# A change to a kernel

A Trainium2 kernel in Tile. Each change is traced through the code before it is run; then its result is given, and at the end why.

## The inputs

From the reference program:

~~~python
D_MODEL = 1024
BATCH = 1
SEQ = 1024
DEPTH = 1
DEC_BATCH = 8
DEC_SEQ = 4
PAST_LEN = 4096
PAGE_SIZE = 128
ATTN_WIDTH = D_MODEL // 2
HEAD_DIM = 64
N_HEADS = ATTN_WIDTH // HEAD_DIM
N_KV_HEADS = 2
GROUP = N_HEADS // N_KV_HEADS
KV_WIDTH = N_KV_HEADS * HEAD_DIM
WINDOW = 128
POOL_WIDTH = D_MODEL - ATTN_WIDTH
POOL_WINDOWS = (2, 4, 8, 16)
N_POOL_GROUPS = len(POOL_WINDOWS)
POOL_GROUP_WIDTH = POOL_WIDTH // N_POOL_GROUPS
POOL_STATE = max(POOL_WINDOWS) - 1
IN_WIDTH = ATTN_WIDTH + 2 * KV_WIDTH + POOL_WIDTH
MIX_WIDTH = ATTN_WIDTH + POOL_WIDTH
D_FF = ((8 * D_MODEL + 3 * 256 - 1) // (3 * 256)) * 256
PLE_DIM = 256
EPS = 1e-6
kernel_name = "hymba_pool_swa_sink_decoder_step"
_drawn_inputs = setup_inputs
def setup_inputs(seed: int = 0) -> dict:
    key = jax.random.key(seed)
    ks = jax.random.split(key, 24)
    f32 = jnp.float32
    def nrm(k, shape, scale):
        return jax.random.normal(k, shape, f32) * scale
    def gain(k, shape):
        return 1.0 + 0.1 * jax.random.normal(k, shape, f32)
    return {
        "x_prompt": nrm(ks[0], (BATCH, SEQ, D_MODEL), 1.0),
        "x_sample": nrm(ks[1], (DEC_BATCH, DEC_SEQ, D_MODEL), 1.0),
        "p_prompt": nrm(ks[2], (DEPTH, BATCH, SEQ, PLE_DIM), 1.0),
        "p_sample": nrm(ks[3], (DEPTH, DEC_BATCH, DEC_SEQ, PLE_DIM), 1.0),
        "cache_k": nrm(ks[4], (DEPTH, DEC_BATCH, WINDOW, N_KV_HEADS, HEAD_DIM), 1.0),
        "cache_v": nrm(ks[5], (DEPTH, DEC_BATCH, WINDOW, N_KV_HEADS, HEAD_DIM), 1.0),
        "state_pool": nrm(ks[6], (DEPTH, DEC_BATCH, POOL_STATE, POOL_WIDTH), 1.0),
        "norm_mix_pre": gain(ks[7], (DEPTH, D_MODEL)),
        "norm_mix_post": gain(ks[8], (DEPTH, D_MODEL)),
        "norm_ffn_pre": gain(ks[9], (DEPTH, D_MODEL)),
        "norm_ffn_post": gain(ks[10], (DEPTH, D_MODEL)),
        "w_in": nrm(ks[11], (DEPTH, D_MODEL, IN_WIDTH), D_MODEL ** -0.5),
        "w_out": nrm(ks[12], (DEPTH, MIX_WIDTH, D_MODEL), MIX_WIDTH ** -0.5),
        "attn_sinks": nrm(ks[13], (DEPTH, N_HEADS), 0.5),
        "w_pool": nrm(ks[14], (DEPTH, N_POOL_GROUPS, POOL_GROUP_WIDTH, POOL_GROUP_WIDTH), POOL_GROUP_WIDTH ** -0.5),
        "pool_scale": gain(ks[15], (DEPTH, POOL_WIDTH)),
        "w_gate": nrm(ks[16], (DEPTH, D_MODEL, D_FF), D_MODEL ** -0.5),
        "w_up": nrm(ks[17], (DEPTH, D_MODEL, D_FF), D_MODEL ** -0.5),
        "w_down": nrm(ks[18], (DEPTH, D_FF, D_MODEL), D_FF ** -0.5),
        "w_ple": nrm(ks[19], (DEPTH, PLE_DIM, D_MODEL), PLE_DIM ** -0.5),
        "w_ple_gate": nrm(ks[20], (DEPTH, D_MODEL, D_MODEL), D_MODEL ** -0.5),
    }
def setup_inputs(seed=0):
    import zlib
    import numpy as np
    out = dict(_drawn_inputs(seed))
    spreads = {}
    factors = {'attn_sinks': 8.0}
    for name, (base, spread) in spreads.items():
        noise = np.random.default_rng([zlib.crc32(name.encode()), seed]).standard_normal(out[name].shape)
        drawn = base * np.exp(spread * noise) if base else spread * noise
        out[name] = __import__('jax').numpy.asarray(drawn.astype(out[name].dtype))
    for name, factor in factors.items():
        out[name] = (out[name] * factor).astype(out[name].dtype)
    return out
~~~

## The kernel

This version passes the check below. Parts that the changes do not touch are left out, as marked.

~~~python
from contextlib import ExitStack
import numpy as np
import concourse.bass as bass
import concourse.tile as tile
from concourse import mybir
from concourse._compat import with_exitstack
from concourse.masks import make_identity
F32 = mybir.dt.float32
F32R = mybir.dt.float32r
AF = mybir.ActivationFunctionType
ALU = mybir.AluOpType
AX = mybir.AxisListType
NOSYNC = mybir.DependencyInfo(mybir.DependencyClass.NoSync, mybir.DependencyReason.DATA)
P = 128
D = 1024
KC = D // P
SEQ = 1024
NDEC, DSEQ = 8, 4
T = SEQ + NDEC * DSEQ
G = 3
N = T // G
NS = (N,) * G
OFF = tuple(N * g for g in range(G + 1))
NX = N
TB = 3
WIN = 128
NB = SEQ // WIN
PW = (2, 4, 8, 16)
PST = 15
FFC = 22
SLAB = 2
NSLAB = FFC // SLAB
QN = T // 4
HN = 2 * QN
PITCH = 320
PIECE = 160
PARTS = {0: ((1, 0, 0, 352),), 1: ((0, 352, 0, 176), (1, 352, 176, 176)), 2: ((0, 0, 0, 352),)}
FIRST = 14
LOOK = 4
PLE = 256
EPS = 1e-6
NEG = -1.0e30
UPRE = 16
UEXT = PST + DSEQ
ULEN = UPRE + SEQ + NDEC * UEXT
W_PAIRS = 4
W_RAW = 3
ROWS = 11
WARM = 9
A_SLOTS = 28
@with_exitstack
def trunk_kernel(
    ctx: ExitStack,
    tc: tile.TileContext,
    x,
    p,
    w_in,
    w_out_a,
    w_out_b,
    w_pool,
    w_gu,
    w_dn,
    w_pg,
    w_ple,
    gains,
    pscale,
    sink_p,
    sink_d,
    masks,
    dmask,
    pfix,
    ck,
    cv,
    st,
    y_o,
    kp_o,
    vp_o,
    pp_o,
    ks_o,
    vs_o,
    vn_o,
    ps_o,
):
    nc = tc.nc
    te, ve, se, ge = nc.tensor, nc.vector, nc.scalar, nc.gpsimd
    cpool = ctx.enter_context(tc.tile_pool(name="cpool", bufs=1))
    wpool = ctx.enter_context(tc.tile_pool(name="wpool", bufs=1))
    apool = ctx.enter_context(tc.tile_pool(name="apool", bufs=1))
    spool = ctx.enter_context(tc.tile_pool(name="spool", bufs=2))
    singles = ExitStack()
    psum = [singles.enter_context(tc.tile_pool(name="psum", bufs=8, space=bass.MemoryType.PSUM))]
    dpool = ctx.enter_context(tc.tile_pool(name="dpool", bufs=1, space=bass.MemoryType.DRAM))
    cnt = [0]
    def nm(s):
        cnt[0] += 1
        return f"{s}{cnt[0]}"
    def act_tile(shape, dt=F32, s="a"):
        return apool.tile(shape, dt, tag="a", bufs=A_SLOTS, name=nm(s))
    def half(g, dt=F32, s="h"):
        return act_tile([P, 4, NS[g]], dt, s)
    pinned = [False]
    def mt(out, src):
        ins = te.transpose(out, src, ident)
        if pinned[0]:
            tc.keep_in_program_order(ins)
    def mm(*args, **kw):
        ins = te.matmul(*args, **kw)
        if pinned[0]:
            tc.keep_in_program_order(ins)
    early = []
    def pair():
        if early:
            return early.pop(0)
        return psum[0].tile([P, 2, 512], F32, tag="p", name=nm("b"))
    def bank():
        return psum[0].tile([P, 512], F32, tag="b", name=nm("b"))
    def tmp(n, s="t", dt=F32):
        return spool.tile([P, n], dt, tag="row", bufs=ROWS, name=nm(s), padded_shape=[P, HN])
    def row(s="r"):
        return tmp(HN, s).rearrange("p (i n) -> p i n", n=QN)
    def runs(dt=F32, s="f"):
        return act_tile([P, 4, PITCH], dt, s)[:, :, :QN]
    def by_chunk(a):
        return a.rearrange("p (c i) n -> p c i n", i=2)
    def const(shape, src=None, s="c", dt=F32):
        t = cpool.tile(shape, dt, name=nm(s))
        if src is not None:
            nc.scalar.dma_start(t, src)
        return t
    gn = const([P, 4, KC])
    xr = {(0, 0): half(0, s="xr")}
    for dst, src in ((xr[0, 0][:, 0, :], x[:, 0, OFF[0] : OFF[1]]), (gn, gains)):
        tc.keep_in_program_order(nc.scalar.dma_start(dst, src))
    psc, skp, skd = const([P, 4]), const([P, 8]), const([P, 2])
    ident = const([P, P])
    make_identity(nc, ident)
    ones = const([P, P])
    ge.memset(ones, 1.0)
    mean_r = const([P, P], dt=F32R)
    ge.tensor_scalar(mean_r, ones, 1.0 / D, None, op0=ALU.mult)
    epst = const([P, 1])
    ge.memset(epst, EPS)
    plan = []
    fixed = [False]
    kept = [False]
    def keep(ins):
        if kept[0]:
            tc.keep_in_program_order(ins)
        return ins
    def fix(ins):
        if fixed[0]:
            tc.keep_in_program_order(ins)
    def split(hi, lo, src, alone=False):
        fix(ve.tensor_copy(hi, src) if alone else se.copy(hi, src))
        fix(ve.tensor_tensor(lo, src, hi.bitcast(F32), op=ALU.subtract))
    raws, pairs = {}, {}
    in_a = set()
    queued = []
    def queue(ins):
        if queued and queued[0] is not None:
            tc.add_manual_dep(ins.ins, queued[0], NOSYNC, reason="order of loads")
        if queued:
            queued[0] = ins.ins.name
    def w_load(j):
        if j >= len(plan) or j in raws:
            return
        src, shape = plan[j]
        t = act_tile(shape) if j in in_a else wpool.tile(shape, F32, tag="wr", bufs=W_RAW, name=nm("wr"))
        queue(keep(nc.sync.dma_start(t, src)))
        raws[j] = t
    def w_tile(shape, s):
        return wpool.tile(shape, F32R, tag="wp", bufs=2 * W_PAIRS, name=nm(s))
    def w_split(j, home=None):
        if j >= len(plan) or j in pairs:
            return
        w_load(j)
        shape = plan[j][1]
        hi, lo = (home(shape, F32R) if home else w_tile(shape, s) for s in ("wh", "wl"))
        split(hi, lo, raws[j])
        pairs[j] = (hi, lo)
    def weights(j, ahead=W_PAIRS - 1):
        for i in range(j, j + ahead + 1):
            w_split(i)
            w_load(i + 1)
        return pairs[j]
    def add_plan(src, shape):
        plan.append((src, shape))
        return len(plan) - 1
    U0 = [add_plan(w_in[6 + c], [P, KC, P]) for c in range(4)]
    WK = add_plan(w_in[0], [P, KC, P])
    WV = add_plan(w_in[1], [P, KC, P])
    WQ = [add_plan(w_in[2 + c], [P, KC, P]) for c in range(4)]
    WOP = [add_plan(w_out_a[1, j], [P, 4, 256]) for j in range(2)]
    WOA, WO = [], []
    for _ in range(2):
        WOA.append([add_plan(w_out_a[0, j], [P, 4, 256]) for j in range(2)])
        WO.append([None] * 4 + [add_plan(w_out_b[m], [P, KC, P]) for m in range(4)])
    ITEMS = []
    def item(kind, *js):
        ITEMS.append((kind, js))
        return len(ITEMS) - 1
    def direct_item(src, shape):
        return item("direct", add_plan(src, shape))
    def row_plan(c, i):
        return add_plan(w_gu[c, i], [P, KC, P])
    AHEAD = [(c, (0,)) for c in range(FIRST)]
    AHEAD += [(c, (1,)) for c in range(FIRST)]
    AHEAD += [(c, (0, 1)) for c in range(FIRST, FFC)]
    WA = [item("direct", row_plan(c, 0)) for c, _ in AHEAD]
    WG = []
    for c in range(FFC):
        jg, ju = row_plan(c, 0), row_plan(c, 1)
        in_a.add(ju)
        WG.append((jg, ju))
    SETS = [list(range(i, min(i + 2, NSLAB))) for i in range(0, NSLAB, 2)]
    DOWN = ("P1", "P2", "S2", "S3", "P4", "S1", "S4")
    PLAIN = {"P1": "11", "P2": "12", "P4": "22"}
    DFORM = ("S3", "S1", "S2", "S4")
    OPERAND = {"P1": "B11", "P2": "B21", "P4": "T4", "S2": "T2", "S3": "T3", "S1": "T1", "S4": "B22"}
    WDN = {}
    down_d = [dpool.tile([P, len(ps), 4, 512], F32, name=nm("dd")) for ps in SETS]
    def down_quarter(q, e):
        ps = SETS[e]
        r, c = int(q[1]) - 1, int(q[0]) - 1
        return w_dn[ps[0] : ps[0] + len(ps), c, :, r, :].rearrange("s p n -> p s n")
    for k in DOWN:
        for e, ps in enumerate(SETS):
            if k in PLAIN:
                src = down_quarter(PLAIN[k], e)
# ... lines 230 to 232 left out
    PAIRS = ((5, 4), (7, 6), (1, 0), (3, 2))
    FORMS = ("S2", "S4", "S3", "S1")
    LATE = ("S4", "S1", "S2", "S3", "P4")
    gate_d = [dpool.tile([P, 4, 2, 512], F32, name=nm("gd")) for _ in range(4)]
# ... lines 237 to 242 left out
    for k in LATE:
        for n, (a, b) in enumerate(PAIRS):
            if k == "P4":
                W2[k, a] = item("half", add_plan(w_pg[b][:, 4:8, :], [P, 4, P]), 0)
# ... lines 247 to 250 left out
    def plans(kind, js):
        return () if kind == "loaded" else js[:1] if kind == "half" else js
    def half_tile(j, k):
        t = w_tile([P, KC, P], "w2")
        hl = t[:, 0:4, :], t[:, 4:8, :]
        split(*hl, raws[j][:, k : k + 4, :])
        return hl
    def need(k, ahead=LOOK):
        for i in range(len(made), max(k + 1, min(k + ahead + 1, until[0]))):
            kind, js = ITEMS[i]
            if kind == "loaded":
                made[i] = w_tile([P, 2, 512], "wf")
                queue(nc.sync.dma_start(made[i].bitcast(F32), js[0]))
                continue
            for j in plans(kind, js):
                w_load(j)
            if kind == "direct":
                w_split(js[0], act_tile if i == WE[1] else None)
                made[i] = pairs[js[0]]
            else:
                made[i] = half_tile(*js)
            for kind, js in ITEMS[i + 1 : min(i + 3, until[0])]:
                for j in plans(kind, js):
                    w_load(j)
        return made[k]
    now, dve = [0.0], [0.0]
    chains = []
    share = [0.6]
    def step(ch):
        try:
            load, wait = next(ch[0])
        except StopIteration:
            chains.remove(ch)
            return
        dve[0] = max(dve[0], now[0]) + load / share[0]
        ch[1] = dve[0] + wait
    def turn(n):
        now[0] += n
        for ch in [ch for ch in chains if ch[2]] or list(chains):
            while ch in chains and ch[1] <= now[0]:
                step(ch)
    def chain(steps, wait=0, alone=False):
        chains.append([steps, now[0] + wait, alone])
    def finish(ch_list):
        for ch in ch_list:
            for _ in ch[0]:
                pass
            chains.remove(ch)
    divide = [0]
    def gemm(ps, ops, start=True, stop=True, onto=False):
        last = len(ops) - 1
        kw = dict(skip_group_check=True) if onto else {}
        start = start and not onto
        for i, (wh, wl, xh, xl) in enumerate(ops):
            divide[0] -= divide[0] > 1
            if divide[0] == 1 and not (start and i == 0):
                divide[0] = 0
                for cols in (slice(0, PIECE), slice(PIECE, ps.shape[-1])):
                    mm(ps[:, cols], wh, xh[:, cols], start=False, stop=False, **kw)
            else:
                mm(ps, wh, xh, start=start and i == 0, stop=False, **kw)
            mm(ps, wh, xl, start=False, stop=False, **kw)
            mm(ps, wl, xh, start=False, stop=stop and i == last, **kw)
            turn(3 * ps.shape[-1] / N)
    def ops8(w, xs):
        wh, wl = w
        return [
            (wh[:, k, :], wl[:, k, :], xs[k // 4][0][:, k % 4, :], xs[k // 4][1][:, k % 4, :])
            for k in range(KC)
        ]
    ordered = [True]
    def order(ins):
        if ordered[0]:
            tc.keep_in_program_order(ins)
    summed = []
    def rstd_steps(acc, wait=8, refine=10):
        n = acc.shape[1]
        hl = [tmp(n, "hl", F32R) for _ in range(2)]
        order(se.copy(hl[0], acc))
        order(ve.tensor_tensor(hl[1], acc, hl[0].bitcast(F32), op=ALU.subtract))
        summed.append(n)
        yield 4, wait
        if n == HN:
            ps = pair()[:, :, :QN]
            two = [ps[:, i, :] for i in range(2)]
        else:
            ps = bank()[:, :n]
            two = [ps]
        m = n // len(two)
        for i, v in enumerate(two):
            for h in range(2):
                mm(v, mean_r, hl[h][:, i * m : (i + 1) * m], start=h == 0, stop=h == 1)
        sq, low = tmp(n, "sq"), tmp(n, "lw")
        def like_ps(a):
            return a.rearrange("p (i n) -> p i n", n=m) if len(two) > 1 else a
        order(se.activation(like_ps(acc), ps, AF.Abs_reciprocal_sqrt, bias=epst))
        order(se.activation(sq, acc, AF.Square))
        order(se.activation(low, acc, AF.Identity, scale=-0.5))
        yield 0, refine
        order(ve.scalar_tensor_tensor(like_ps(sq), ps, epst, like_ps(sq), op0=ALU.add, op1=ALU.mult))
        order(ve.scalar_tensor_tensor(acc, sq, 3.0, low, op0=ALU.subtract, op1=ALU.mult))
        return acc
    def acc_tile(g):
        return tmp(NS[g], "acc")
    def sum_halves(sqs, g, pin=lambda ins: ins):
        a, b = sqs
        add = pin(ve.tensor_tensor(a, a, b, op=ALU.add))
        if g == 1:
            order(add)
        pin(ve.tensor_tensor(a[:, 0:2, :], a[:, 0:2, :], a[:, 2:4, :], op=ALU.add))
        acc = acc_tile(g)
        pin(ve.tensor_tensor(acc, a[:, 0, :], a[:, 1, :], op=ALU.add))
        return acc
    def bc4(r):
        return r.unsqueeze(1).to_broadcast([P, 4, r.shape[1]])
    def load(dst, src):
        tc.keep_in_program_order(nc.sync.dma_start(dst, src))
    tc.keep_in_program_order(se.activation(const([P, 1]), epst, AF.Abs_reciprocal_sqrt))
    warm = bank()
    for _ in range(WARM):
        te.matmul(warm[:, :P], ones, ones, start=True, stop=True)
    def x_load(g, h, cuts=(0, 4)):
        if (g, h) not in xr:
            xr[g, h] = half(g, s="xr")
        for a, b in zip(cuts, cuts[1:]):
            load(xr[g, h][:, a:b, :], x[:, 4 * h + a : 4 * h + b, OFF[g] : OFF[g + 1]])
    xs, acc1, r1 = [[None] * 2 for _ in range(G)], [None] * G, [None] * G
    def x_operand(g, h, behind=False):
        t = xr[g, h]
        hi, lo = half(g, F32R), half(g, F32R)
        for c in range(4):
            gc = gn[:, 0, 4 * h + c : 4 * h + c + 1]
            fix(se.activation(hi[:, c, :], t[:, c, :], AF.Identity, scale=gc))
            ins = ve.scalar_tensor_tensor(
                lo[:, c, :], t[:, c, :], gc, hi[:, c, :].bitcast(F32), op0=ALU.mult, op1=ALU.subtract
            )
            (order if behind else fix)(ins)
        xs[g][h] = hi, lo
    def x_square(g, h):
        t = xr[g, h]
        fix(se.activation(t, t, AF.Square))
        return t
    def fixing(ins):
        fix(ins)
        return ins
    def x_squares(g, done=()):
        sqs = [*done] + [x_square(g, h) for h in range(len(done), 2)]
        acc1[g] = sum_halves(sqs, g, fixing)
    def u_load(c, h):
        j = U0[c]
        if h == 0:
            shape = plan[j][1]
            raws[j] = act_tile(shape) if c == 3 else wpool.tile(shape, F32, tag="wr", bufs=W_RAW, name=nm("wr"))
        load(raws[j][:, 4 * h : 4 * h + 4, :], plan[j][0][:, 4 * h : 4 * h + 4, :])
    def u_split(c, h):
        j = U0[c]
        if h == 0:
            pairs[j] = w_tile(plan[j][1], "wh"), w_tile(plan[j][1], "wl")
        split(*(t[:, 4 * h : 4 * h + 4, :] for t in pairs[j]), raws[j][:, 4 * h : 4 * h + 4, :], (c, h) == (0, 0))
    u_load(0, 0)
    x_load(0, 0, (1, 2, 4))
# ... lines 412 to 434 left out
    wpl = wpool.tile([P, 4, P], F32, tag="wr", bufs=W_RAW, name="wpl")
    nc.sync.dma_start(wpl, w_pool)
    mixp, mixa = [None] * G, [None] * G
    def mix_tiles(g):
        return half(g, F32R, "mh"), half(g, F32R, "ml")
# ... lines 440 to 448 left out
    def toks(a, g):
        lo, hi = UPRE + OFF[g], UPRE + min(SEQ, OFF[g + 1])
        parts = [(a[:, lo:hi], slice(0, hi - lo))]
        if hi - lo < NS[g]:
            d = a[:, UPRE + SEQ : ULEN].rearrange("p (b t) -> p b t", t=UEXT)
            parts.append((d[:, :, PST:], slice(hi - lo, NS[g])))
        return parts
    def like(a, v):
        return a.rearrange("p (b t) -> p b t", t=DSEQ) if len(v.shape) == 3 else a
    us, ups = [], {}
    for c in range(4):
        ue = act_tile([P, ULEN])
        ge.memset(ue[:, 0:UPRE], 0.0)
        us.append(ue)
    def u_decode(c):
        return us[c][:, UPRE + SEQ : ULEN].rearrange("p (b t) -> p b t", t=UEXT)
    def u_prod(c, g, h):
        if h == 0:
            ups[c, g] = bank()
        ps = ups[c, g][:, : NS[g]]
        wh, wl = pairs[U0[c]]
        xh, xl = xs[g][h]
        for k in range(4):
            mm(ps, wh[:, 4 * h + k, :], xh[:, k, :], start=h == 0 and k == 0, stop=False)
            if g == h == 0:
                mm(ps, wl[:, 4 * h + k, :], xh[:, k, :], start=False, stop=False)
                mm(ps, wh[:, 4 * h + k, :], xl[:, k, :], start=False, stop=False)
            else:
                mm(ps, wh[:, 4 * h + k, :], xl[:, k, :], start=False, stop=False)
                mm(ps, wl[:, 4 * h + k, :], xh[:, k, :], start=False, stop=h == 1 and k == 3)
    def u_evict(c, g):
        for v, cols in toks(us[c], g):
            ve.tensor_tensor(v, like(ups[c, g][:, cols], v), like(r1[g][:, cols], v), op=ALU.mult)
    def u_norm(steps, g):
        try:
            next(steps)
        except StopIteration as e:
            r1[g] = e.value
# ... lines 487 to 529 left out
    def u_pool(c):
# ... lines 531 to 533 left out
        s = ue
        two = [act_tile([P, ULEN]) for _ in range(min(2, c + 1))]
        for sh in range(c + 1):
            k = 1 << sh
            s2 = two[sh % 2]
            lo = 2 * k - 1
            ge.tensor_tensor(s2[:, lo:ULEN], s[:, lo:ULEN], s[:, lo - k : ULEN - k], op=ALU.add)
# ... lines 541 to 549 left out
    def u_mix(c):
        for g in range(G):
            ps = bank()
            hi, lo = mixp[g][0][:, c, :], mixp[g][1][:, c, :]
            gemm(ps[:, : NS[g]], [(wplh[:, c, :], wpll[:, c, :], hi, lo)])
            gc = psc[:, c : c + 1]
            se.activation(hi, ps[:, : NS[g]], AF.Identity, scale=gc)
            ve.scalar_tensor_tensor(lo, ps[:, : NS[g]], gc, hi.bitcast(F32), op0=ALU.mult, op1=ALU.subtract)
    qm = act_tile([P, NDEC * P + 4 * NDEC * DSEQ], s="qm")
    ge.memset(qm, 0.0)
    qkv = [act_tile([P, T]) for i in range(2)]
    for i, j in enumerate([WK, WV, *WQ]):
        w = weights(j)
        if i < 4:
            qkv.append(act_tile([P, T]))
        dst = qkv[i]
        for g in range(G):
# ... lines 567 to 577 left out
    QS = P + DSEQ
# ... lines 579 to 591 left out
        ps = bank()
# ... lines 593 to 600 left out
    ps = bank()
# ... lines 602 to 605 left out
        at = lo_tok
# ... lines 607 to 617 left out
    def softmax(t, nh, scale, sk, nsk):
        mx = spool.tile([P, nh], F32, tag="mx", name=nm("mx"))
        ve.tensor_reduce(mx, t, axis=AX.X, op=ALU.max)
        nmx = spool.tile([P, nh], F32, tag="nmx", name=nm("nmx"))
        ve.scalar_tensor_tensor(nmx, mx, -scale, nsk, op0=ALU.mult, op1=ALU.min)
        es = spool.tile([P, nh], F32, tag="es", name=nm("es"))
        ve.tensor_tensor(es, sk, nmx, op=ALU.add)
        se.activation(es, es, AF.Exp)
        sm = spool.tile([P, nh], F32, tag="sm", name=nm("sm"))
# ... lines 627 to 634 left out
    def m4(i, n=4):
        return am[:, i, :].unsqueeze(1).to_broadcast([P, n, WIN])
    def v4(a):
        return a.rearrange("p (c k) -> p c k", k=WIN)
    def scores(b):
# ... lines 640 to 655 left out
        for kv in range(2):
            tk = t[:, 4 * kv : 4 * kv + 4, :]
            if b:
                for i in range(2):
                    two = both[kv][i].rearrange("p (c w k) -> p c w k", w=2, k=WIN)
                    th = tk[:, 2 * i : 2 * i + 2, :]
                    se.copy(th, two[:, :, 0, :])
                    ve.copy_predicated(th, m4(0, 2).bitcast(mybir.dt.int32), two[:, :, 1, :])
            else:
                ve.tensor_tensor(tk, v4(both[kv][0]), m4(1), op=ALU.add)
# ... lines 666 to 682 left out
    def values(b, parts):
        ptx, pty = parts
        heads = [(slice(64 * kv, 64 * kv + 64), slice(4 * kv, 4 * kv + 4)) for kv in range(2)]
        if not b:
            o = bank()
            for cols, hs in heads:
# ... lines 689 to 691 left out
        os2 = [bank() for _ in range(2)]
        halves = [slice(0, 64), slice(64, P)]
        for cols, hs in heads:
            for o, qs in zip(os2, halves):
                mm(o[cols, :256], vmix[:, b, cols], ptx[:, hs, qs], start=True, stop=False)
        for kv, (cols, hs) in enumerate(heads):
            for i in range(2):
                lo = (i + kv) % 2
                qs = halves[lo]
                mm(os2[lo][cols, :256], vtok[qs, b - 1 + lo, cols], pty[qs, hs, qs], start=False, stop=True)
        for o, qs in zip(os2, halves):
            put(o, b * WIN + qs.start, 64)
    ckt = act_tile([P, NDEC, WIN])
    cvt = act_tile([P, NDEC, P])
    NK = WIN + NDEC * DSEQ
# ... lines 707 to 710 left out
    def dscores():
        t = act_tile([P, 2, NK])
        kvs = [(kv, slice(64 * kv, 64 * kv + 64), bank()) for kv in range(2)]
        for b in range(NDEC):
            for _, rows, ps in kvs:
                mm(ps[:, :WIN], qm[rows, b * P : (b + 1) * P], ckt[rows, b, :], start=b == 0, stop=b == NDEC - 1)
        for _, rows, ps in kvs:
            mm(ps[:, WIN:NK], qd[rows], kT[rows, SEQ:], start=True, stop=True)
        for kv, _, ps in kvs:
            ve.tensor_tensor(t[:, kv, :], ps[:, :NK], dmt[:, kv, :], op=ALU.add)
        softmax(t, 2, 0.125, skd, nskd)
        return t
    def dturned(t):
        pt = act_tile([P, 4, P])
        ps = bank()
        for kv in range(2):
            mt(ps[:, kv * P : (kv + 1) * P], t[:, kv, :WIN])
            mt(ps[: NDEC * DSEQ, (2 + kv) * P : (3 + kv) * P], t[:, kv, WIN:])
        two = ps.rearrange("p (k r) -> p k r", r=P)
        ve.tensor_copy(pt[:, 0:2, :], two[:, 0:2, :])
        ve.tensor_copy(pt[: NDEC * DSEQ, 2:4, :], two[: NDEC * DSEQ, 2:4, :])
        return pt
    def dvalues(pt, o):
        heads = [slice(64 * kv, 64 * kv + 64) for kv in range(2)]
        for kv, cols in enumerate(heads):
            mm(o[cols, :P], vdec[:, cols], pt[: NDEC * DSEQ, 2 + kv, :], start=True, stop=False)
        by_b = lambda a: a.rearrange("p (c b j) -> p c b j", c=4, j=DSEQ)
        for b in range(NDEC):
            for kv, cols in enumerate(heads):
                mm(
                    by_b(o[cols, :P])[:, :, b, :],
# ... lines 742 to 746 left out
    def out_pool(m, g):
        wh, wl = weights(WOP[m // 2], 1)
        cols = slice((m % 2) * P, (m % 2 + 1) * P)
        ps = bank()
        hi, lo = mixp[g]
        gemm(ps[:, : NS[g]], [(wh[:, k, cols], wl[:, k, cols], hi[:, k, :], lo[:, k, :]) for k in range(4)])
        se.copy(ys[g][0][:, m, :], ps[:, : NS[g]])
    acc = [acc_tile(g) for g in range(G)]
    def squares_into(acc_g, src, first):
        if first:
            se.activation(acc_g, src, AF.Square)
        else:
            sq = tmp(src.shape[-1], "sq")
            se.activation(sq, src, AF.Square)
            ve.tensor_tensor(acc_g, acc_g, sq, op=ALU.add)
    def out_attn(m, g):
        wh, wl = weights(WOA[g != 2][m // 2], 1)
        cols = slice((m % 2) * P, (m % 2 + 1) * P)
        ps = bank()
        hi, lo = mixa[g]
        gemm(ps[:, : NS[g]], [(wh[:, k, cols], wl[:, k, cols], hi[:, k, :], lo[:, k, :]) for k in range(4)])
        yv = ys[g][0][:, m, :]
        ve.tensor_tensor(yv, yv, ps[:, : NS[g]], op=ALU.add)
        squares_into(acc[g], yv, m == 0)
        se.activation(yv, yv, AF.Identity, scale=gn[:, 1, m : m + 1])
    def out_proj(m, g):
        w = weights(WO[g != 2][m], 0)
        ps = bank()
        if ys[g][1] is None:
            ys[g][1] = half(g, s="y")
        gemm(ps[:, : NS[g]], ops8(w, [mixa[g], mixp[g]]))
        se.activation(ys[g][1][:, m - 4, :], ps[:, : NS[g]], AF.Identity, scale=gn[:, 1, m : m + 1])
        squares_into(acc[g], ps[:, : NS[g]], False)
    fill = [(out_pool, m, g) for m in range(4) for g in (2, 0, 1)]
    fill += [(out_attn, m, 2) for m in range(4)] + [(out_proj, m, 2) for m in range(4, KC)]
    def filler(n):
        for _ in range(n):
            if fill:
                f, *at = fill.pop(0)
                f(*at)
    blocks = [5, 6, 7, 0, 1, 2, 3, 4]
# ... lines 788 to 820 left out
    x1d = [[dpool.tile([P, 4, HN], F32, name=nm("x1d")) for _ in range(2)] for _ in range(2)]
    raw = [[None] * 2 for _ in range(2)]
    fx, ready = {}, set()
    def ffn_steps(g):
# ... lines 825 to 834 left out
        for h in range(2):
            for b, to, lo, n in PARTS[g]:
                nc.sync.dma_start(x1d[b][h][:, :, to : to + n], x1[g][h][:, :, lo : lo + n])
            for c in range(4):
                k = 4 * h + c
                for b, to, lo, n in PARTS[g]:
                    if raw[b][h] is None:
                        raw[b][h] = [runs(s="fr") for _ in range(2)]
                    while n:
                        i, at = to // QN, to % QN
                        m = min(n, QN - at)
                        ve.scalar_tensor_tensor(
                            raw[b][h][c // 2][:, 2 * (c % 2) + i, at : at + m],
# ... lines 848 to 869 left out
        def sums(out, a, b):
            for t in range(2):
                ve.tensor_tensor(out[t], a[t], b[t], op=ALU.subtract)
        def keep(key, src):
            to[key] = [[runs(F32R, "fh") for _ in range(2)] for _ in range(2)]
            for t in range(2):
                split(to[key][0][t], to[key][1][t], src[t])
# ... lines 877 to 889 left out
    def operand(key, i=None):
        while (key not in fx) if i is None else ((key, i) not in ready):
            step(chains[0])
        return fx[key]
# ... lines 894 to 903 left out
    for m in range(4, KC):
        out_proj(m, 0)
        need(0, m - 4)
    chain(ffn_steps(0), 19)
    share[0] = 0.6
    spilled = {}
    evens = []
    def stage(key, pair_, src):
        spilled[key, pair_] = dpool.tile([P, 2, QN], F32, name=nm("xd"))
        keep(nc.sync.dma_start(spilled[key, pair_], src))
    def chunk_put(c, h0, h1):
        def sub(out, a, b):
            keep(ve.tensor_tensor(out, a, b, op=ALU.subtract))
        pair_, slot = c // SLAB, c % SLAB
        if slot == 0:
            stage("B11", pair_, h0)
            yield
            t1 = row("t1")
            sub(t1, h1, h0)
            stage("T1", pair_, t1)
            evens[:] = t1, h1
            return
        t1, b12 = evens
        stage("B21", pair_, h0)
        stage("B22", pair_, h1)
        yield
        t2, t4 = row("t2"), row("t4")
        sub(t2, h1, t1)
        stage("T2", pair_, t2)
        sub(t4, h0, t2)
        stage("T4", pair_, t4)
        sub(b12, h1, b12)
        stage("T3", pair_, b12)
    def quarter_sums(a1, a2):
        a11, a12, a21, a22 = a1[:, 0:4, :], a1[:, 4:8, :], a2[:, 0:4, :], a2[:, 4:8, :]
        for out, a, b, op in (
            (a22, a21, a22, ALU.add),
            (a21, a11, a21, ALU.subtract),
            (a11, a22, a11, ALU.subtract),
            (a12, a12, a11, ALU.subtract),
        ):
            keep(ge.tensor_tensor(out, a, b, op=op))
    w_forms = {}
    def w_raws(c):
        if c < FFC:
            for j in WG[c]:
                w_load(j)
    def w_half(c):
        if c < FFC:
            w_forms[c] = {"P4": half_tile(WG[c][1], 4)}
    def w_split2(c, i):
        if c < FFC:
            hl = w_tile([P, KC, P], "sh"), w_tile([P, KC, P], "sl")
            split(*hl, raws[WG[c][i]])
            for h, k in enumerate((("S2", "S4"), ("S3", "S1"))[i]):
                w_forms[c][k] = quarter(hl, h)
    def ops4(w, x, i):
        at = [(k // 2, 2 * (k % 2) + i) for k in range(4)]
        return [
            (w[0][:, k, :], w[1][:, k, :], x[0][t][:, j, :], x[1][t][:, j, :]) for k, (t, j) in enumerate(at)
        ]
    def product(w, x, onto=None, between=None):
        ps = pair()[:, :, :QN] if onto is None else onto
        for i in range(2):
            gemm(ps[:, i, :], ops4(w, x, i), onto=onto is not None)
            if between and i == 0:
                between()
        return ps
    def add(out, a, b, op=ALU.add):
        keep(ve.tensor_tensor(out, a, b, op=op))
    def quarter(w, h):
        return tuple(t[:, 4 * h : 4 * h + 4, :] for t in w)
    p_d = [dpool.tile([P, 2, 2, QN], F32, name=nm("pd")) for _ in range(FFC)]
    second = []
    lag = [0]
    def ahead(w, c, i):
        lag[0] += 1
        if lag[0] in (10, 28):
            divide[0] = 1
        while len(second) > (4 if lag[0] < 5 else 1):
            second.pop(0)()
        wg = need(w)
        ps = bank()[:, :QN]
        gemm(ps, ops4(quarter(wg, 0), operand("B11", i), i))
        st = row("st")
        fix(se.copy(st[:, 0, :], ps))
        def rest():
            gemm(ps, ops4(quarter(wg, 1), operand("B21", i), i), onto=True)
            fix(se.copy(st[:, 1, :], ps))
            nc.sync.dma_start(p_d[c][:, :, i, :], st)
        second.append(rest)
    parts = {}
    def part_load(c):
        if c < FFC:
            parts[c] = act_tile([P, 2, 2, QN], s="p")
            keep(nc.sync.dma_start(parts[c], p_d[c]))
    sums = []
    def sums_on(n=1):
        if not sums:
            sums.append(down_sums())
        for _ in range(n):
            next(sums[0], None)
    unput = []
    flow = {}
    def chunk(c):
        kept[0] = fixed[0] = True
        p = parts.pop(c)
        p1, c11 = p[:, 0], p[:, 1]
        w = w_forms.pop(c)
        w_raws(c + 2)
        part_load(c + 1)
        if c + 1 < FFC:
            quarter_sums(*(raws[j] for j in WG[c + 1]))
        put = iter(())
        if unput:
            last, h0, h1, c12 = unput.pop()
            keep(se.activation(c12, c12, AF.Silu))
        keep(se.activation(c11, c11, AF.Silu))
        s2 = product(w["S2"], operand("T2"))
        if c:
            add(h1, h1, c12, ALU.mult)
            put = chunk_put(last, h0, h1)
            next(put, None)
        add(p1, p1, s2)
        sums_on(2 + c % 2)
        for _ in put:
            pass
        if c == 1:
            divide[0] = 1
        u4 = row("u4")
        add(u4, p1, product(w["S4"], operand("B22")))
        u3 = row("u3")
        add(u3, p1, product(w["S3"], operand("T3")))
        if c == FFC - 2:
            sums_on(4 * NSLAB)
        if c == FFC - 1:
            need(WDN["P1", 0], 0)
        w_split2(c + 1, 0)
        c21 = row("c21")
        add(c21, u3, product(w["P4"], operand("T4")))
        add(c21, c21, c11, ALU.mult)
        if c == FFC - 1:
            for n in range(2):
                x_split(n)
        w_split2(c + 1, 1)
        w_half(c + 2)
        if c == FFC - 1:
            x_split(2)
        p5 = product(w["S1"], operand("T1"))
        add(u3, u3, p5)
        add(u4, u4, p5)
        unput.append((c, c21, u3, u4))
        if c == FFC - 1:
            need(WDN["P1", 1], 0)
            x_split(3)
            keep(se.activation(u4, u4, AF.Silu))
            add(u3, u3, u4, ALU.mult)
            unput[:] = [chunk_put(c, c21, u3)]
# ... lines 1062 to 1064 left out
    x2d = [[dpool.tile([P, 4, HN], F32, name=nm("x2d")) for _ in range(2)] for _ in range(2)]
    pls = [None] * 2
    acc3 = [None] * 2
    def by_row(a):
        return a.rearrange("p (i n) -> p i n", n=QN)
    def half_squares(o):
        sqs = [runs(s="sq") for _ in range(2)]
        for sq, y in zip(sqs, o):
            se.activation(sq, y, AF.Square)
        add(sqs[0], sqs[0], sqs[1])
        return sqs[0]
    def folded(b, sq):
        acc3[b] = tmp(HN, "acc")
        add(by_row(acc3[b]), sq[:, 0:2, :], sq[:, 2:4, :])
    def ple_operand(b):
        hi, lo = runs(F32R, "pl"), runs(F32R, "pl")
        for k in range(2):
            pr = row("pr")
            nc.sync.dma_start(pr, by_row(p[:, k, HN * b : HN * (b + 1)]))
            v = slice(2 * k, 2 * k + 2)
            split(hi[:, v, :], lo[:, v, :], pr)
        pls[b] = hi, lo
    def x2_load(b, h):
        x2[b][h] = [runs(s="x2") for _ in range(2)]
        for t in range(2):
            src = x1d[b][h][:, 2 * t : 2 * t + 2, :].rearrange("p c (i n) -> p (c i) n", n=QN)
            nc.sync.dma_start(x2[b][h][t], src)
    def x2_make(b, h, t, r):
        y, xt = os_[b][h][t], x2[b][h][t]
        for j in range(2):
            m = 4 * h + 2 * t + j
            v = y[:, 2 * j : 2 * j + 2, :]
            ve.scalar_tensor_tensor(v, v, gn[:, 3, m : m + 1], by_row(r), op0=ALU.mult, op1=ALU.mult)
        add(xt, xt, y)
    def x2_put(b, h, t):
        dst = x2d[b][h][:, 2 * t : 2 * t + 2, :].rearrange("p c (i n) -> p (c i) n", n=QN)
        ins = nc.sync.dma_start(dst, x2[b][h][t])
        if queued[0] is not None:
            tc.add_manual_dep(ins.ins, queued[0], NOSYNC, reason="order of loads")
    def operand_tiles(key):
        e7[key] = [[runs(F32R, "eh") for _ in range(2)] for _ in range(2)]
    def operand_split(key, t, src):
        split(e7[key][0][t], e7[key][1][t], src)
    def gate_sums(n):
        two = []
        for m in PAIRS[n]:
            t = act_tile([P, KC, P], s="ws")
            nc.sync.dma_start(t, w_pg[m])
            two.append(t)
        yield
        quarter_sums(*two)
        yield
        for j, t in enumerate(two):
            hl = [act_tile([P, 2, 512], F32R, "ws") for _ in range(2)]
            split(*hl, t.rearrange("p (f k) n -> p f (k n)", f=2))
            yield
            for h, v in enumerate(hl):
                nc.sync.dma_start(gate_d[n][:, 2 * j : 2 * j + 2, h, :], v.bitcast(F32))
            yield
    def down_sums():
        def slab(s):
            if s < NSLAB:
                for c in range(2):
                    t = act_tile([P, 2, 512], s="ds")
                    keep(nc.sync.dma_start(t, w_dn[s, c]))
                    held.append(t)
        held = []
        slab(0)
        for s in range(NSLAB):
            y, x = held
            del held[:]
            dst = down_d[s // 2][:, s % 2]
            for i, (out, a, b, op) in enumerate(
                (
                    (x[:, 1], x[:, 0], x[:, 1], ALU.add),
# ... lines 1140 to 1150 left out
            keep(nc.sync.dma_start(dst[:, 2:4], y))
    e7 = {}
    xops = {}
    got, halved = {}, set()
    def x_get(upto):
        for n in range(len(DOWN) * NSLAB):
            if n <= upto:
                x_load(n)
                x_split(n)
    def x_load(n):
        if n not in got:
            k, c = DOWN[n // NSLAB], n % NSLAB
            got[n] = runs(F32R, "xo")
            queue(keep(nc.sync.dma_start(got[n][:, 2:4, :].bitcast(F32), spilled[OPERAND[k], c])))
    def x_split(n):
        if n not in halved:
            t = got[n]
            halved.add(n)
            split(t[:, 0:2, :], t[:, 2:4, :], t[:, 2:4, :].bitcast(F32))
            xops[n] = t
    def down(k, banks, onto=False, ends=None, order_=(0, 1, 2, 3), behind=None, far=6, groups=((0,), (1,), (2,), (3,), (4, 5))):
        n0 = DOWN.index(k) * NSLAB
        for es in groups:
            ops = []
            for e in es:
                for i, c in enumerate(SETS[e]):
                    x_get(n0 + c + far)
                wh, wl = need(WDN[k, e], 2)
                if (k, e) in (("P1", 1), ("S1", 2)):
                    divide[0] = 1
                for i, c in enumerate(SETS[e]):
                    ops.append((c, wh[:, i, :], wl[:, i, :], xops.pop(n0 + c)))
            for j in order_:
                cols = slice(j * P, (j + 1) * P)
                if banks[j] is None:
                    banks[j] = pair()[:, :, :QN]
                for c, wh, wl, t in ops:
                    for q in range(2):
                        gemm(
                            banks[j][:, q, :],
                            [(wh[:, cols], wl[:, cols], t[:, q, :], t[:, 2 + q, :])],
                            c == 0,
                            c == NSLAB - 1,
                            onto=onto,
                        )
                if 5 in es:
                    ends(j, banks[j])
                if behind:
                    behind(es[0], j)
            if es[-1] == 1:
                kept[0] = fixed[0] = False
    def out_half():
        return [runs(s="o") for _ in range(2)]
    def at_j(o, j):
        return o[j // 2][:, 2 * (j % 2) : 2 * (j % 2) + 2, :]
    for n, (w, (c, qs)) in enumerate(zip(WA, AHEAD)):
        left = len(WA) - n
        for i in qs:
            ahead(w, c, i)
            if left == 1 and i == 0:
                fixed[0] = True
                w_split2(0, 0)
        if left == 5:
            w_raws(0)
        if left == 4:
            w_half(0)
            quarter_sums(*(raws[j] for j in WG[0]))
        if left == 2:
            w_raws(1)
            part_load(0)
    w_split2(0, 1)
    while second:
        second.pop(0)()
    fixed[0] = False
    w_half(1)
    singles.close()
    psum[0] = ctx.enter_context(tc.tile_pool(name="pairs", bufs=4, space=bass.MemoryType.PSUM))
    early[:] = [pair(), pair()]
    for c in range(FFC):
        if c == FFC - 1:
            until[0] = len(ITEMS)
            dn = [plans(*ITEMS[WDN["P1", e]])[0] for e in range(3)]
            kept[0] = True
            w_load(dn[0])
            for n in range(4):
                x_load(n)
            w_load(dn[1])
            for n in range(4, 6):
                x_load(n)
            w_load(dn[2])
            kept[0] = False
        chunk(c)
    kept[0] = fixed[0] = True
    share[0] = 0.5
    queued[:] = [None]
    gates_at = [0]
    gates = (x for n in range(4) for x in gate_sums(n))
    def gates_on(e, j):
        if e == 1 and j == 0 and unput:
            for _ in unput.pop():
                pass
        gates_at[0] += j == 3
        if j == 3 and gates_at[0] > 2:
            next(gates, None)
    def squares_end(o, b):
        def end(v):
            sq = row("sq")
            se.activation(sq, v, AF.Square)
            add(by_row(acc3[b]), by_row(acc3[b]), sq)
        return end
    u = out_half()
    banks = [None] * 4
    down("P1", banks, ends=lambda j, ps: se.copy(at_j(u, j), ps), behind=gates_on)
    os_[0][0] = c11 = out_half()
    down("P2", banks, onto=True, ends=lambda j, ps: se.copy(at_j(c11, j), ps), behind=gates_on)
    folded(0, half_squares(c11))
    down("S2", [None] * 4, ends=lambda j, ps: add(at_j(u, j), at_j(u, j), ps), behind=gates_on)
    u3 = out_half()
    down("S3", [None] * 4, ends=lambda j, ps: add(at_j(u3, j), at_j(u, j), ps), behind=gates_on)
    ple_operand(0)
    os_[0][1] = c21 = out_half()
    def c21_end(j, ps):
        v = at_j(c21, j)
        add(v, at_j(u3, j), ps)
        squares_end(c21, 0)(v)
    down("P4", [None] * 4, ends=c21_end, far=4, behind=gates_on)
    for _ in gates:
        pass
    norm = rstd_steps(acc3[0])
    se.activation(tmp(1), epst, AF.Abs_reciprocal_sqrt)
    ordered[0] = True
    next(norm)
    def alpha_steps(r):
        for h in range(2):
            operand_tiles(f"B{h + 1}1")
            for t in range(2):
                x2_make(0, h, t, r)
                yield 34, 0
                operand_split(f"B{h + 1}1", t, x2[0][h][t])
                yield 16, 0
                x2_put(0, h, t)
    def norm_behind(e, j):
        if e == 0 and j == 0:
            for h in range(2):
                x2_load(0, h)
        if e == 0 and j == 1:
            next(norm)
        if e == 0 and j == 2:
            try:
                next(norm)
            except StopIteration as x:
                ordered[0] = False
                chain(alpha_steps(x.value), 0)
    def s1_end(j, ps):
        for o in (u3, u):
            add(at_j(o, j), at_j(o, j), ps)
    down("S1", [None] * 4, ends=s1_end, behind=norm_behind, far=4, groups=((0, 1), (2,), (3,), (4, 5)))
    os_[1] = [u, u3]
    folded(1, half_squares(u3))
    def u_end(j, ps):
        if chains:
            finish(list(chains))
        v = at_j(u, j)
        add(v, v, ps)
        squares_end(u, 1)(v)
    down("S4", [None] * 4, ends=u_end, far=4)
    def embed(w, m, b, halves=(0, 1)):
        ph, pl = pls[b]
        wh, wl = need(w, 2)
        cols = slice((m % 4) * P, (m % 4 + 1) * P)
        pp = pair()[:, :, :QN]
        for i in halves:
            gemm(pp[:, i, :], [(wh[:, k, cols], wl[:, k, cols], ph[:, 2 * k + i, :], pl[:, 2 * k + i, :]) for k in range(2)])
        return pp
    def x2_row(m, b):
        t = row("xm")
        nc.sync.dma_start(t, by_row(x2d[b][m // 4][:, m % 4, :]))
        return t
    LAST = ((slice(0, 1), slice(0, QN)),), tuple((slice(1, 2), slice(c, c + QN // 2)) for c in (0, QN // 2))
    WHOLE = ((slice(0, 2), slice(0, QN)),)
    def ple_end(gate, xm, pp, m, b, pieces=WHOLE, onto=None, sg=None):
        sg = row("sg") if sg is None else sg
        for at in pieces:
            at = (slice(None), *at)
            g = gate[at]
            if onto is not None:
                add(onto[at], onto[at], g)
                g = onto[at]
            se.activation(sg[at], g, AF.Sigmoid)
        pp = pp() if callable(pp) else pp
        for at in pieces:
# ... lines 1342 to 1346 left out
    def two_rows(s):
        t = runs(s=s)
        return t[:, 0:2, :], t[:, 2:4, :]
# ... lines 1350 to 1402 left out
    def on(n=1):
        for _ in range(n):
            next(beta, None)
    on()
    u2 = {}
    for a, _ in PAIRS:
        ps = product(need(W1[a][0], 6), e7["B11"])
# ... lines 1410 to 1416 left out
        def between():
            on()
            divide[0] = 3
        if not first:
            on()
        product(need(W1[a][1], 6), e7["B21"], ps, between if first else None)
# ... lines 1423 to 1426 left out
    for k in LATE:
        for g in range(2):
            for i in range(2):
                a, b = PAIRS[2 * g + i]
                w = need(W2[k, a], 5)
                if k != "P4":
                    w = [w[:, h].rearrange("p (k n) -> p k n", n=P) for h in range(2)]
                last = k == LATE[-1] and g == i == 1
                key = {"S4": "B22", "P4": "T4"}.get(k, "T" + k[1])
                if not last:
                    ps = product(w, e7[key])
                if k == "S4":
# ... lines 1439 to 1458 left out
                else:
                    xm = x2_row(b, 0)
                    if not last:
                        ple_end(ps, xm, embed(WE[b // 4], b, 0), b, 0, onto=u2[a])
                        on()
                        continue
                    sg = row("sg")
                    for h, pieces in enumerate(LAST):
                        ps = pair()[:, :, :QN]
                        gemm(ps[:, h, :], ops4(w, e7[key], h))
                        ple_end(ps, xm, lambda: embed(WE[b // 4], b, 0, (h,)), b, 0, pieces, u2[a], sg)
                on()
    on(20)
TOKENS = np.r_[2 * N : T, N : N + N // 2, 0:N, N + N // 2 : 2 * N]
_OUTS = [
# ... lines 1474 to 1482 left out
def _layout(i):
    f = lambda a: np.asarray(a, dtype=np.float32) if not isinstance(a, np.ndarray) else a
    i = {k: f(v) for k, v in i.items()}
    tok = lambda a, s, c: np.concatenate([a.reshape(-1, c), s.reshape(-1, c)]).reshape(T, c // P, P).transpose(2, 1, 0)
# ... lines 1487 to 1490 left out
    tiles = lambda w: w.reshape(w.shape[0] // P, P, w.shape[1] // P, P).transpose(2, 1, 0, 3)
# ... lines 1492 to 1524 left out
def kernel(**inputs):
# ... lines 1526 to 1529 left out
    for name, a in _layout(inputs).items():
        arrays[f"in_{name}_dram"] = a
        args.append(nc.dram_tensor(f"in_{name}_dram", a.shape, mybir.dt.from_np(a.dtype), kind="ExternalInput").ap())
    for name, shape in _OUTS:
        args.append(nc.dram_tensor(f"out_{name}_dram", shape, F32, kind="ExternalOutput").ap())
    with tile.TileContext(nc) as tc:
        trunk_kernel(tc, *args)
    r = _run(nc, [arrays], core_ids=[0])
# ... lines 1538 to 1552 left out
~~~

## The check

Each version is built for the chip and then run in the instruction-level simulator with its race detector on. The run must end, and the outputs must be finite and agree with the reference within bounds. A version can fail by a data race, a semaphore race, a deadlock, NaN or inf, wrong values, a read of memory that it has not written, or a refusal by the build. The simulator fills memory that was never written with NaN and refuses most reads of bytes that still belong to an earlier tile. Tile gives a tile its slot at its first write; tiles of one tag take their slots in the order in which the code first writes them, while other ready work may be reordered; a deadlock over slots is found when the kernel is built.

## Change 1, to the kernel above

~~~diff
--- before.py
+++ after.py
@@ -87,8 +87,11 @@
     wpool = ctx.enter_context(tc.tile_pool(name="wpool", bufs=1))
     apool = ctx.enter_context(tc.tile_pool(name="apool", bufs=1))
     spool = ctx.enter_context(tc.tile_pool(name="spool", bufs=2))
-    singles = ExitStack()
-    psum = [singles.enter_context(tc.tile_pool(name="psum", bufs=8, space=bass.MemoryType.PSUM))]
+    SIDES = "left", "right"
+    ends, psum = [ExitStack(), ExitStack()], []
+    def psum_pool(n, bufs, end):
+        return end.enter_context(tc.tile_pool(name=f"psum{n}", bufs=bufs, space=bass.MemoryType.PSUM, side=SIDES[n % 2]))
+    psum[:] = [psum_pool(n, 4, end) for n, end in enumerate(ends)]
     dpool = ctx.enter_context(tc.tile_pool(name="dpool", bufs=1, space=bass.MemoryType.DRAM))
     cnt = [0]
     def nm(s):
@@ -107,13 +110,14 @@
         ins = te.matmul(*args, **kw)
         if pinned[0]:
             tc.keep_in_program_order(ins)
-    early = []
-    def pair():
-        if early:
-            return early.pop(0)
-        return psum[0].tile([P, 2, 512], F32, tag="p", name=nm("b"))
+    spot, narrow = [0], [False]
+    def pair(counts=1):
+        spot[0] += counts
+        return psum[(spot[0] - counts) // 2 % 2].tile([P, 2, 512], F32, tag="p", name=nm("b"))
     def bank():
-        return psum[0].tile([P, 512], F32, tag="b", name=nm("b"))
+        spot[0] += 1
+        n = 1 if narrow[0] else (spot[0] - 1) // 4 % 2
+        return psum[n].tile([P, 512], F32, tag="b", name=nm("b"))
     def tmp(n, s="t", dt=F32):
         return spool.tile([P, n], dt, tag="row", bufs=ROWS, name=nm(s), padded_shape=[P, HN])
     def row(s="r"):
@@ -331,7 +335,7 @@
         summed.append(n)
         yield 4, wait
         if n == HN:
-            ps = pair()[:, :, :QN]
+            ps = pair(0)[:, :, :QN]
             two = [ps[:, i, :] for i in range(2)]
         else:
             ps = bank()[:, :n]
@@ -983,6 +987,7 @@
         while len(second) > (4 if lag[0] < 5 else 1):
             second.pop(0)()
         wg = need(w)
+        narrow[0] = lag[0] > 38
         ps = bank()[:, :QN]
         gemm(ps, ops4(quarter(wg, 0), operand("B11", i), i))
         st = row("st")
@@ -1223,9 +1228,10 @@
         second.pop(0)()
     fixed[0] = False
     w_half(1)
-    singles.close()
-    psum[0] = ctx.enter_context(tc.tile_pool(name="pairs", bufs=4, space=bass.MemoryType.PSUM))
-    early[:] = [pair(), pair()]
+    for n, end in enumerate(ends):
+        end.close()
+        psum[n] = psum_pool(n + 2, 2, ctx)
+    spot[0] = 0
     for c in range(FFC):
         if c == FFC - 1:
             until[0] = len(ITEMS)
~~~

### Trace

1. Hunks in order.
 - PSUM pools: one 8-buffer pool becomes two 4-buffer pools, `psum0` on the left and `psum1` on the right, each with its own ExitStack.
 - `pair`/`bank`: a counter `spot` picks the pool. Pairs change pool every 2, banks every 4, and `narrow` forces pool 1. The `early` list is gone.
 - `rstd_steps`: the HN-wide norm uses `pair(0)`, which does not advance `spot`.
 - `ahead`: `narrow[0] = lag[0] > 38`.
 - Transition: each side is closed and a 2-buffer pair pool opened on it, then `spot[0] = 0`.

2. Space. A bank tile is `[P, 512]` F32, 2 KiB per partition. Four per pool give 8 KiB, and two pools give the 16 KiB of PSUM. A pair is 4 KiB, so two per pool again give 8 KiB a side and 16 KiB in all. Does one pool ever hold both tags? In phase one `pair` would come only from `if n == HN` with HN = 528, while the accumulators there are NS[g] = 352 wide (`acc_tile`), so `bank()[:, :n]` is taken. In phase two the printed callers are `product`, `down`, `embed`, the last loop and the HN norm, all pairs. The totals fit exactly.

3. Order of closing. `end.close()` for n = 0 closes the left pool while the right one stays open. `psum_pool(2, 2, ctx)` has side `SIDES[0]`, left, into the space just freed. For n = 1 the right pool closes and pool 3, `SIDES[1]`, takes its place. Each side is last in, first out, and pools 2 and 3 unwind with `ctx`. The Trainium skill does not describe `side`; the printed call relies on each side being a separate stack.

4. Names. Could `ends` be replaced before the closing loop? `down(..., ends=None, ...)` is a parameter, and `def end(v)` in `squares_end` and `s1_end` are separate names or scopes. The printed trunk scope assigns `ends` once. `psum` is mutated in place, and the closures read `psum[...]` at call time, so after the loop they see the new pools. No printed line still uses `early` or `singles`.

5. Banks in phase one. `warm` is number 0, pool 0; numbers 0 to 3 go to pool 0, 4 to 7 to pool 1, 8 to 11 to pool 0. Any eight consecutive numbers give four per pool. Could a tile wait for one that is released only by later code? `values` holds `os2`, two banks, and `dscores` holds two; neither can fill a pool of four. `u_prod` holds `ups[c, g]` between h = 0 and h = 1, and `scores` holds `both`; their calling order or bodies are partly left out, so their overlap cannot be counted here.

6. Banks in `ahead`. While `lag[0] < 5` the queue is cut to 4 before a new bank, so five are open at most. The new tile is k, the open ones k-1 to k-4. Four consecutive plus the new one put at most four in any one pool, and that pool's older tiles have had their `rest()` traced, whose `se.copy` releases them. A bank of `rstd_steps` may sit in between, taking a number too; a pool then sees at most its own group of four consecutive numbers plus unreleased members of its preceding group, which lie at least five numbers back. With five open plus one norm bank, only one or two can be that old, and the group's first member needs one slot only. As the group fills, the older ones are popped in order. No wait on later code follows from the printed lines.

7. Narrow stage. AHEAD makes 14 + 14 + 8·2 = 44 calls, so lag 39 to 44 take pool 1. From lag 5 the queue is cut to 1 before each new bank, so at most two are open, against four slots. At lag 39 pool 1 may also hold older banks, but those beyond the last entry of `second` have had their final `se.copy` traced. The loop `while second: second.pop(0)()` empties the rest before the pools close. Pool 0's last bank is taken at lag 38 or earlier and its `rest()` is traced before the pools close, so closing it leaves no access traced afterwards; pool 2 reuses its bytes only after those accessors, which Tile's releases order.

8. Pairs in a chunk. There are five products: S2, S4, S3, P4 and S1, with pools 0,0,1,1,0 for c = 0, then 0,1,1,0,0 for c = 1. Each result is read by an `add` traced before the next product, and p5 is read by two adds directly after it. One live pair per moment of the trace cannot block a pool of two. A middle chunk, c = 11, starts at 55: pools 1,0,0,1,1. After c = 21, `spot` is 110.

9. Pairs in `down`. P1 takes 110 to 113: 55 % 2 = 1, so pools 1,1,0,0, all four slots. P2 continues in the same `banks` with `onto=True` and takes none. `gates_on` issues loads, sums and splits without PSUM. S2 takes 114 to 117, S3 118 to 121, P4 122 to 125, each two per pool, and each earlier quartet is read by its `ends`.

10. The norm inside S1 is the tightest place. S1 starts at 126: banks 0 and 1 are in pool 63 % 2 = 1. After j = 1, `next(norm)` calls `pair(0)`: 128 // 2 = 64, pool 0. Then banks 2 (128) and 3 (129) are also in pool 0. Three tiles want two slots: norm and bank 2 take them, bank 3 needs a release. Is norm's last read traced before bank 3? `norm_behind` at j == 2 runs the second `next(norm)`, with the STT `like_ps(sq), ps, epst`, before the loop reaches j = 3. Those reads need the two mean matmuls and `sq`, none of which depends on bank 3. Banks 2 and 3 stay open for all groups, but norm does not. With a counted pair, bank 3 would have fallen into pool 1 beside banks 0 and 1, which stay open; `counts=0` is what avoids that. This closes.

11. S4 takes 130 to 133, two per pool, after `s1_end` read S1's. In the tail `spot` is 134. `product(..., ps, between)` keeps one pair open while `on()` runs; the second norm is called and stepped in `beta_steps`, left out. Suppose norm and ps share a pool: the next pair waits for ps, whose second product is already traced, so one slot keeps turning. In `ple_end` with `embed`, two pairs are open at once: the product and pp. They would block only if the norm were still open in the same pool; how far beta has stepped by then is not printed. In the last loop `gate` and `pp` alternate with nothing printed holding a third.

12. Accumulation and collisions. Each `start` matmul clears bits over its own 2 KiB bank. A pair's halves are 512 columns apart, one bank each, as before, and tiles never share a bank. Readers on ScalarE and VectorE follow through Tile's per-bank dependencies, and no value or shape changes. Wrong numbers have no source in the diff.

13. Weighing. No fault was found in the printed lines. The riskiest new access is bank 3 of S1 in pool 0, closed by the `next(norm)` at `e == 0 and j == 2` together with `pair(0)`. What remains is a slot deadlock in left-out code (`scores`, the u phase, beta) where eight shared banks became two sets of four. The forecast is a pass.

Verdict before the run: it passes the check (chance of passing: 80 in 100).

### Result

The version passed the check.

## Why change 1 passed

A near version deadlocked:

~~~text
DeadlockException: Deadlock detected!
Tile wh1419_10515 (needed by I-10517, InstTensorCopy from kernel.py::162) is waiting for a slot of tag 'wp' of pool 'wpool' (bufs=8); all of that tag's slots are held by wh1376_10236, wh1380_10246, wh1394_10360, wh1399_10374, wl1377_10237, wl1381_10247, wl1395_10361, wl1400_10375.
Tile b1412_10475 (needed by I-10476, InstMatmult from kernel.py::108) is waiting for a slot of tag 'p' of pool 'pairs0' (bufs=2); all of that tag's slots are held by b1402_10380, b1407_10413.
[cut]
~~~

From that version to this one (the hunks that bear on the fault; 3 others are left out):

~~~diff
--- before.py
+++ after.py
@@ -109,18 +111,12 @@
         if pinned[0]:
             tc.keep_in_program_order(ins)
-    spot, halves, narrow = [0], [], [False]
-    def two(pool):
-        return pool.tile([P, 2, 512], F32, tag="p", name=nm("b"))
-    def pair():
+    spot, narrow = [0], [False]
+    def pair(counts=1):
+        spot[0] += counts
+        return psum[(spot[0] - counts) // 2 % 2].tile([P, 2, 512], F32, tag="p", name=nm("b"))
+    def bank():
         spot[0] += 1
-        return two(sums2[spot[0] // 2 % 2])
-    def bank():
-        spot[0] += 0 if halves else 1
-        if not halves and (narrow[0] or spot[0] % 6 > 3):
-            halves.append(two(sums2[0]))
-            return halves[0][:, 0, :]
-        if halves:
-            return halves.pop()[:, 1, :]
-        return sums2[1].tile([P, 512], F32, tag="b", name=nm("b"))
+        n = 1 if narrow[0] else (spot[0] - 1) // 4 % 2
+        return psum[n].tile([P, 512], F32, tag="b", name=nm("b"))
     def tmp(n, s="t", dt=F32):
         return spool.tile([P, n], dt, tag="row", bufs=ROWS, name=nm(s), padded_shape=[P, HN])
@@ -340,5 +336,5 @@
         yield 4, wait
         if n == HN:
-            ps = pair()[:, :, :QN]
+            ps = pair(0)[:, :, :QN]
             two = [ps[:, i, :] for i in range(2)]
         else:
@@ -1234,7 +1229,8 @@
     fixed[0] = False
     w_half(1)
-    singles.close()
-    sums2[1] = ctx.enter_context(tc.tile_pool(name="pairs1", bufs=2, space=bass.MemoryType.PSUM))
-    spot[0] = 1
+    for n, end in enumerate(ends):
+        end.close()
+        psum[n] = psum_pool(n + 2, 2, ctx)
+    spot[0] = 0
     for c in range(FFC):
         if c == FFC - 1:
~~~

The tightest place is `down("S1", ...)`. With groups `((0, 1), (2,), (3,), (4, 5))`, all four product pairs stay open to the end, and the HN-wide norm takes a fifth pair between banks 1 and 2.

`ps = pair(0)[:, :, :QN]` keeps the split even. S1 starts at `spot` 126 (22·5 + 4·4), so banks 0 and 1 go to `psum[1]`. The norm, bank 2 and bank 3 go to `psum[0]`. The norm's last PSUM read is traced at `e == 0 and j == 2`, before bank 3, so its slot comes free.

The near version counted the norm and computed `sums2[spot[0] // 2 % 2]` from 1. Banks 0, 1 and 3 then fall in `pairs0`, the norm and bank 2 in the other pool. The message fits exactly. From b1402 to b1407 there are four names for `x2_load`. After b1407 come the norm's pair, sq, lw and bank 2, then bank 3: b1412. Banks 0 and 1 need later weights; wh1419 waits for `wp` slots, likely held for bank 3's unstarted matmuls. That closes the cycle.

The deciding rule, that a slot must not wait on a tile whose end depends on the waiter, comes from the message. Which of these two starts is used does not decide it: counting the norm breaks either.

On a chip. No chip run of this version is shown, and a pass in the simulator leaves that open.

The trace in hindsight. Step 10 decided it, and its counterfactual (bank 3 "beside banks 0 and 1") is the near version's fault with the pools swapped.

Step 6 sets its bound too high at "five are open at most": for `lag[0] < 5` the list holds at most three before a new bank, and at lag 5 it is cut to 1, so at most four are open. Its "k-1 to k-4" is false, since at most three are open beside the new tile; the conclusion survives.

Step 10's "two mean matmuls" are four: two halves, two operands each.

Steps 5 and 11 rested on left-out lines (`scores`, `u_prod` calls, the steps of `beta`); step 3 rested on how `side` behaves. The pass settles these doubts for the build and simulator.

To carry over. When PSUM slots are dealt to two pools by a counter, write out the pool of each tile across every span where tiles stay open through several weight groups. Include any norm or helper tile taken in between, and check that the tile reusing its slot is traced after its last read.
